# A change to a kernel

A Trainium2 kernel in Tile for eight cores. Each change is traced through the code before it is run; then its result is given, and at the end why.

## The inputs

From the reference program:

~~~python
D_MODEL = 2048
BATCH = 1
SEQ = 256
DEPTH = 1
SSM_EXPAND = 2
D_INNER = SSM_EXPAND * D_MODEL
SSM_HEAD_DIM = 64
SSM_HEADS = D_INNER // SSM_HEAD_DIM
SSM_GROUPS = 8
SSM_STATE = 128
SSM_CONV = 4
SSM_CHUNK = 128
SSM_GN = SSM_GROUPS * SSM_STATE
SSM_CONV_DIM = D_INNER + 2 * SSM_GN
ATTN_HEADS = 32
ATTN_KV_HEADS = 4
ATTN_HEAD_DIM = 64
ATTN_GROUP = ATTN_HEADS // ATTN_KV_HEADS
ATTN_WIDTH = ATTN_HEADS * ATTN_HEAD_DIM
KV_WIDTH = ATTN_KV_HEADS * ATTN_HEAD_DIM
WINDOW = 128
N_BRANCH = 2
D_FF = 5632
FFN_CONV = 3
NORM_EPS = 1e-5
IN_SPLITS = (D_INNER, D_INNER + SSM_CONV_DIM, D_INNER + SSM_CONV_DIM + SSM_HEADS,
             D_INNER + SSM_CONV_DIM + SSM_HEADS + ATTN_WIDTH,
             D_INNER + SSM_CONV_DIM + SSM_HEADS + ATTN_WIDTH + KV_WIDTH,
             D_INNER + SSM_CONV_DIM + SSM_HEADS + ATTN_WIDTH + 2 * KV_WIDTH)
IN_PROJ_DIM = D_INNER + SSM_CONV_DIM + SSM_HEADS + ATTN_WIDTH + 2 * KV_WIDTH + N_BRANCH * D_MODEL
def setup_float32(seed: int = 0) -> dict:
    key = jax.random.key(0)
    ks = jax.random.split(key, 20)
    f32 = jnp.float32
    L = DEPTH
    def nrm(k, shape, scale):
        return jax.random.normal(k, shape, f32) * scale
    dt0 = jnp.exp(jax.random.uniform(ks[5], (L, SSM_HEADS), f32, np.log(1e-3), np.log(1e-1)))
    dt_bias = dt0 + jnp.log(-jnp.expm1(-dt0))
    return {
        'x': nrm(ks[0], (BATCH, SEQ, D_MODEL), 1.0),
        'attn_norm_w': 1.0 + nrm(ks[1], (L, D_MODEL), 0.02),
        'w_in': nrm(ks[2], (L, D_MODEL, IN_PROJ_DIM), D_MODEL ** -0.5),
        'ssm_conv_w': nrm(ks[3], (L, SSM_CONV, SSM_CONV_DIM), SSM_CONV ** -0.5),
        'ssm_conv_b': nrm(ks[4], (L, SSM_CONV_DIM), 0.02),
        'dt_bias': dt_bias,
        'a_log': jnp.log(jax.random.uniform(ks[6], (L, SSM_HEADS), f32, 1.0, 16.0)),
        'd_skip': 1.0 + nrm(ks[7], (L, SSM_HEADS), 0.02),
        'ssm_norm_w': 1.0 + nrm(ks[8], (L, D_INNER), 0.02),
        'attn_sinks': nrm(ks[9], (L, ATTN_HEADS), 0.5),
        'w_ssm_out': nrm(ks[10], (L, D_INNER, D_MODEL), D_INNER ** -0.5),
        'w_attn_out': nrm(ks[11], (L, ATTN_WIDTH, D_MODEL), ATTN_WIDTH ** -0.5),
        'w_o': nrm(ks[12], (L, D_MODEL, D_MODEL), D_MODEL ** -0.5),
        'ffn_norm_w': 1.0 + nrm(ks[13], (L, D_MODEL), 0.02),
        'w_ffn_in': nrm(ks[14], (L, D_MODEL, 2 * D_FF), D_MODEL ** -0.5),
        'ffn_conv_w': nrm(ks[15], (L, FFN_CONV, D_FF), FFN_CONV ** -0.5),
        'ffn_conv_b': nrm(ks[16], (L, D_FF), 0.02),
        'w_ffn_out': nrm(ks[17], (L, D_FF, D_MODEL), D_FF ** -0.5),
        'final_norm_w': 1.0 + nrm(ks[18], (D_MODEL,), 0.02),
    }
def setup_float32(seed=0):
    import zlib
    import numpy as np
    out = dict(_drawn_inputs(seed))
    spreads = {}
    factors = {'attn_norm_w': 3.119,
     'ssm_conv_b': 3.874,
     'd_skip': 64.0,
     'ssm_norm_w': 5.382,
     'attn_sinks': 12.249,
     'ffn_norm_w': 3.886,
     'ffn_conv_b': 5.672,
     'final_norm_w': 8.07}
    for name, (base, spread) in spreads.items():
        noise = np.random.default_rng([zlib.crc32(name.encode()), seed]).standard_normal(out[name].shape)
        drawn = base * np.exp(spread * noise) if base else spread * noise
        out[name] = __import__('jax').numpy.asarray(drawn.astype(out[name].dtype))
    for name, factor in factors.items():
        out[name] = (out[name] * factor).astype(out[name].dtype)
    return out
def setup_inputs():
    return {k: jnp.asarray(v).astype(jnp.bfloat16) for k, v in setup_float32(0).items()}
~~~

## The kernel

This version passes the check below.

~~~python
import ml_dtypes
import numpy as np
import concourse.bass as bass
from concourse import mybir
BF = mybir.dt.bfloat16
F32 = mybir.dt.float32
ALU = mybir.AluOpType
ACT = mybir.ActivationFunctionType
AX = mybir.AxisListType
G8 = [list(range(8))]
EPS = 1e-5
BIG = 1.0e30
NUNITS = 9
T1 = 11
T2 = 8
HP = 264
def input_shard_spec():
    return {}
def kernel(tc, ins, outs):
    nc = tc.nc
    V, S, P, PE, SY = nc.vector, nc.scalar, nc.gpsimd, nc.tensor, nc.sync
    pid = nc.partition_id()
    x = ins["x"][0]
    w_in = ins["w_in"][0]
    fpool = tc.sbuf_pool(name="fixed", bufs=1)
    wpool = tc.sbuf_pool(name="wts", bufs=1)
    apool = tc.sbuf_pool(name="acts", bufs=1)
    pspool = tc.psum_pool(name="ps", bufs=1)
    man = tc.manual_schedule()
    with fpool as fp, wpool as wp, apool as ap, pspool as ps, man:
        def mm(shape, dt=F32):
            return ps.tile(shape, dt, tag="mm", bufs=4, name="mm")
        def aux(shape, dt=F32):
            return ps.tile(shape, dt, tag="aux", bufs=4, name="aux")
        at_all = fp.tile([128, 8, 2, 256], BF, name="at_all")
        y_all = [fp.tile([128, 8, 4, 128], BF, name=f"y_all{m}") for m in range(2)]
        mx_all = [fp.tile([128, 8, 2, 128], BF, name=f"mx_all{m}") for m in range(2)]
        h_all = [y_all[m][:].rearrange("p r a b -> p (r a b)")[:, 0:8 * HP].rearrange("p (r a) -> p r a", r=8) for m in range(2)]
        fin = h_all
        hid_x = fp.tile([128, 8, 4, 128], BF, name="hid_x")
        hid_a = [at_all[:].rearrange("p r a b -> p (r a b)").rearrange("p (r a b) -> p r a b", r=8, a=4), hid_x[:]]
        hid_b = [mx_all[m][:] for m in range(2)]
        shared = [at_all, hid_x] + y_all + mx_all
        with tc.collective(replica_groups=G8, shared_outs=[t[:] for t in shared], sems=15) as cc:
            body(tc, ins, outs, pid, cc, fp, wp, ap, mm, aux, at_all, y_all, mx_all, h_all, hid_a, hid_b, fin)
def body(tc, ins, outs, pid, cc, fp, wp, ap, mm, aux, at_all, y_all, mx_all, h_all, hid_a, hid_b, fin):
    nc = tc.nc
    V, S, P, PE, SY = nc.vector, nc.scalar, nc.gpsimd, nc.tensor, nc.sync
    x = ins["x"][0]
    w_in = ins["w_in"][0]
    sem = list(cc.sems)
    def gather(dst, src, i, pat):
        inc = cc.remote_dma_broadcast_einops(dst, src, remote_sem=sem[i], repeat=pat)
        cc.wait_inc(sem[i], inc, acquire=[dst])
    def a2a(dst, src, i, pat):
        inc = cc.remote_dma_broadcast_einops(dst, src, remote_sem=sem[i], rearrange=pat)
        cc.wait_inc(sem[i], inc, acquire=[dst])
    ident = fp.tile([128, 128], BF, name="ident")
    P.memset(ident[:], 0.0)
    P.affine_select(out=ident[:], in_=ident[:], pattern=[[-1, 128]], compare_op=ALU.not_equal, fill=1.0, base=0, channel_multiplier=1)
    mh = fp.tile([128, 2], F32, name="mh")
    P.memset(mh[:], -0.5)
    epst = fp.tile([128, 1], F32, name="epst")
    P.memset(epst[:], EPS)
    avg = fp.tile([128, 1], BF, name="avg")
    P.memset(avg[:], 1.0 / 2048.0)
    ones32 = fp.tile([128, 128], F32, name="ones32")
    P.memset(ones32[:], 1.0)
    identf_t = fp.tile([128, 128], F32, name="identf")
    identf = identf_t[:]
    P.memset(identf, 0.0)
    P.affine_select(out=identf, in_=identf, pattern=[[-1, 128]], compare_op=ALU.not_equal, fill=1.0, base=0, channel_multiplier=1)
    x_tok = fp.tile([128, 2, 2048], BF, tag="xs8", name="x_tok")
    pk_a = ap.tile([16, 128], BF, tag="t1k", bufs=T1, name="pk_a")
    S.dma_start(out=pk_a[:], in_=ins["attn_norm_w"][0].rearrange("(r p) -> r p", p=128))
    sm = fp.tile([128, 24], BF, name="sm")
    S.dma_start(out=sm[:, 0:8], in_=ins["dt_bias"][0][bass.ds(pid * 8, 8)].partition_broadcast(128))
    S.dma_start(out=sm[:, 8:16], in_=ins["a_log"][0][bass.ds(pid * 8, 8)].partition_broadcast(128))
    tbl = fp.tile([128, 2], F32, name="tbl")
    S.activation(out=tbl[:], in_=mh[:], func=ACT.Tanh)
    cw = ins["ssm_conv_w"][0]
    cb = ins["ssm_conv_b"][0]
    pk_c = ap.tile([5, 768], BF, tag="t2k", bufs=T2, name="pk_c")
    P.dma_start(out=pk_c[0:4, 0:512], in_=cw[:, bass.ds(pid * 512, 512)])
    P.dma_start(out=pk_c[0:4, 512:768].rearrange("k (b n) -> k b n", b=2),
                in_=cw[:, 4096:6144].rearrange("k (b n) -> k b n", b=2)[:, :, bass.ds(pid * 128, 128)])
    P.dma_start(out=pk_c[4:5, 0:512], in_=cb[bass.ds(pid * 512, 512)].unsqueeze(0))
    P.dma_start(out=pk_c[4:5, 512:768].rearrange("k (b n) -> k b n", b=2),
                in_=cb[4096:6144].rearrange("(k b n) -> k b n", k=1, b=2)[:, :, bass.ds(pid * 128, 128)])
    P.dma_start(out=sm[:, 16:20], in_=ins["attn_sinks"][0][bass.ds(pid * 4, 4)].partition_broadcast(128))
    with nc.allow_non_contiguous_dma(reason="tiny"):
        for hh in range(2):
            P.dma_start(out=sm[64 * hh:64 * hh + 64, 20:24],
                         in_=ins["d_skip"][0][bass.ds(pid * 8, 8)].rearrange("(j h) -> h j", h=2)[hh].partition_broadcast(64))
    slopes_np = np.exp2(-8.0 / 32 * np.arange(1, 33, dtype=np.float32)).astype(np.float32).reshape(8, 4)
    nsl = fp.tile([128, 4], F32, name="nsl")
    P.dma_start(out=nsl[:], in_=nc.inline_tensor(-slopes_np, name="negslopes")[bass.ds(pid, 1), :].rearrange("a b -> (a b)").partition_broadcast(128))
    cbf = fp.tile([128, 512], BF, name="cbf")
    tri, tgt, mneg = cbf[:, 0:128], cbf[:, 128:256], cbf[:, 256:384]
    ident2 = cbf[:, 384:512]
    P.memset(tri, 1.0)
    P.memset(tgt, 1.0)
    P.memset(mneg, 0.0)
    P.memset(ident2, 0.0)
    P.affine_select(out=tri, in_=tri, pattern=[[1, 128]], compare_op=ALU.is_ge, fill=0.0, base=0, channel_multiplier=-1)
    P.affine_select(out=tgt, in_=tgt, pattern=[[-1, 128]], compare_op=ALU.is_ge, fill=0.0, base=-1, channel_multiplier=1)
    P.affine_select(out=mneg, in_=mneg, pattern=[[1, 128]], compare_op=ALU.is_ge, fill=-BIG, base=0, channel_multiplier=-1)
    P.affine_select(out=ident2, in_=ident2, pattern=[[-1, 128]], compare_op=ALU.not_equal, fill=2.0, base=0, channel_multiplier=1)
    def unit(shape):
        return wp.tile(shape, BF, tag="wu", bufs=NUNITS, name="wu")
    recent = []
    def wload(out, in_, throttle=2):
        ins_ = SY.dma_start(out=out, in_=in_).ins
        if throttle and len(recent) >= throttle:
            tc.add_manual_dep(ins_, recent[-throttle].name,
                              mybir.DependencyInfo(mybir.DependencyClass.Sync, mybir.DependencyReason.DATA), reason="throttle")
        recent.append(ins_)
    def ld_cols(dst, dram, off, n, throttle=2):
        for k in range(2):
            wload(dst[:, 8 * k:8 * k + 8, :], dram[1024 * k:1024 * k + 1024, bass.ds(off, n)].rearrange("(k p) c -> p k c", p=128), throttle)
    def ld_unit(dram, off, n=256, throttle=2):
        t = unit([128, 16, 256])
        ld_cols(t, dram, off, n, throttle)
        return t
    wx = [unit([128, 8, 512]) for _ in range(2)]
    wdt = wp.tile([128, 16, 8], BF, name="wdt")
    for c in range(4):
        SY.dma_start(out=x_tok[:, :, bass.ts(c, 512)],
                     in_=x[:, bass.ts(c, 512)].rearrange("(m p) c -> p m c", p=128))
        if c == 3:
            with nc.allow_non_contiguous_dma(reason="8 dt columns"):
                SY.dma_start(out=wdt[:], in_=w_in[:, bass.ds(pid * 8 + 10240, 8)].rearrange("(k p) c -> p k c", p=128))
        SY.dma_start(out=wx[c // 2][:, 4 * (c % 2):4 * (c % 2) + 4, :], in_=w_in[512 * c:512 * c + 512, bass.ds(pid * 512 + 4096, 512)].rearrange("(k p) c -> p k c", p=128))
    wq = ld_unit(w_in, pid * 256 + 10304, throttle=0)
    wkv = wp.tile([128, 16, 128], BF, name="wkv")
    pid2 = pid // 2
    for i in range(2):
        SY.dma_start(out=wkv[:, :, 64 * i:64 * i + 64], in_=w_in[:, bass.ds(pid2 * 64 + (12352 + 256 * i), 64)].rearrange("(k p) c -> p k c", p=128))
    wbc = unit([128, 16, 256])
    for i in range(2):
        SY.dma_start(out=wbc[:, :, bass.ts(i, 128)], in_=w_in[:, bass.ds(pid * 128 + (8192 + 1024 * i), 128)].rearrange("(k p) c -> p k c", p=128))
    wz = [ld_unit(w_in, pid * 512, throttle=0)]
    wz.append(ld_unit(w_in, pid * 512 + 256, throttle=0))
    wg = [ld_unit(w_in, pid * 256 + (12864 + 2048 * i), throttle=3) for i in range(2)]
    pk_n = ap.tile([6, 128], BF, tag="t1k", bufs=T1, name="pk_n")
    SY.dma_start(out=pk_n[0:4, :], in_=ins["ssm_norm_w"][0][bass.ds(pid * 512, 512)].rearrange("(r p) -> r p", p=128))
    SY.dma_start(out=pk_n[4:6, :], in_=ins["ffn_norm_w"][0][bass.ds(pid * 256, 256)].rearrange("(r p) -> r p", p=128))
    pk_f = ap.tile([4, 704], BF, tag="t2k", bufs=T2, name="pk_f")
    SY.dma_start(out=pk_f[0:3, :], in_=ins["ffn_conv_w"][0][:, bass.ds(pid * 704, 704)])
    SY.dma_start(out=pk_f[3:4, :], in_=ins["ffn_conv_b"][0][bass.ds(pid * 704, 704)].unsqueeze(0))
    wso = []
    for i in range(2):
        wso.append(ld_unit(ins["w_ssm_out"][0][2048 * i:2048 * i + 2048, :], pid * 256, throttle=3))
    wat = ld_unit(ins["w_attn_out"][0], pid * 256, throttle=3)
    fw = fp.tile([128, 256], BF, name="fw")
    SY.dma_start(out=fw[:], in_=ins["final_norm_w"][bass.ds(pid * 256, 256)].partition_broadcast(128))
    wo = unit([128, 16, 256])
    wfi = ins["w_ffn_in"][0]
    wfo_d = ins["w_ffn_out"][0]
    pending = []
    def later(dst, src):
        pending.append((dst, src))
    def issue(n, after=None, width=2):
        for _ in range(min(n, len(pending))):
            dst, src = pending.pop(0)
            wload(dst, src, width)
            if after is not None:
                tc.add_manual_dep(recent[-1], after.ins.name,
                                  mybir.DependencyInfo(mybir.DependencyClass.Sync, mybir.DependencyReason.DATA), reason="gate")
    def later_cols(t, o, off, n):
        for k in range(2):
            later(t[:, 8 * k:8 * k + 8, o:o + n], wfi[1024 * k:1024 * k + 1024, bass.ds(pid * 704 + off, n)].rearrange("(k p) c -> p k c", p=128))
    fg0 = unit([128, 16, 256])
    fgx = [unit([128, 8, 512]) for _ in range(2)]
    fv0 = unit([128, 16, 256])
    fvx = [unit([128, 10, 384]), unit([128, 6, 384])]
    wfo = [unit([128, 16, 256]) for _ in range(3)]
    def later_rows(dst, k0, n, off, w):
        later(dst, wfi[128 * k0:128 * (k0 + n), bass.ds(pid * 704 + off, w)].rearrange("(k p) c -> p k c", p=128))
    for k in range(2):
        later(wo[:, 8 * k:8 * k + 8, :], ins["w_o"][0][1024 * k:1024 * k + 1024, bass.ds(pid * 256, 256)].rearrange("(k p) c -> p k c", p=128))
    later_rows(fgx[0][:, :, 448:512], 0, 8, 5632 + 640, 64)
    later_rows(fgx[1][:, :, 448:512], 8, 8, 5632 + 640, 64)
    for k0, n in ((0, 4), (4, 4), (8, 8)):
        later_rows(fg0[:, k0:k0 + n, :], k0, n, 0, 256)
    for k0, n in ((0, 8), (8, 4), (12, 4)):
        later_rows(fv0[:, k0:k0 + n, :], k0, n, 5632, 256)
    for u in range(2):
        for k in range(2):
            later_rows(fgx[u][:, 4 * k:4 * k + 4, 0:448], 8 * u + 4 * k, 4, 256, 448)
    for u, n in ((0, 5), (1, 3)):
        for k in range(2):
            later_rows(fvx[u][:, n * k:n * k + n, :], 10 * u + n * k, n, 5632 + 256, 384)
    def gate_w(i, k):
        if i < 2:
            return fg0[:, k, 128 * i:128 * i + 128]
        return fgx[k // 8][:, k % 8, 128 * i - 256:128 * i - 128]
    def value_w(i, k):
        if i < 2:
            return fv0[:, k, 128 * i:128 * i + 128]
        return fvx[k // 10][:, k % 10, 128 * i - 256:128 * i - 128]
    wfo_r = wfo_d.rearrange("(r k) c -> k r c", r=8)
    for i in range(5):
        later(wfo[i // 2][:, 8 * (i % 2):8 * (i % 2) + 8, :], wfo_r[128 * i:128 * i + 128, :, bass.ds(pid * 256, 256)])
    wft = wfo[2][:, 8:12, :].rearrange("p a c -> p (a c)").rearrange("p (r c) -> p r c", r=8)
    for f in range(2):
        later(wft[64 * f:64 * f + 64, :, :], wfo_r[640:704, :, bass.ds(pid * 256 + 128 * f, 128)])
    issue(1, width=3)
    def warm(n):
        t = aux([128, 4, 128])
        for _ in range(n):
            PE.matmul(t[:], lhsT=ident[:], rhs=ident[:].unsqueeze(1).to_broadcast([128, 4, 128]), start=True, stop=True, skip_group_check=True)
    warm(4)
    anw = fp.tile([128, 16], F32, name="anw")
    pt = aux([128, 16], BF)
    PE.transpose(pt[:], pk_a[:], ident[0:16, 0:16])
    V.tensor_copy(anw[:], pt[:])
    xT = fp.tile([128, 16, 256], BF, tag="xt8", name="xT")
    ss = fp.tile([128, 2, 4], F32, name="ss")
    scr_t = ap.tile([128, 2, 512], BF, tag="j8", name="scr_t")
    pf0 = [mm([128, 256]) for _ in range(4)]
    def x_square(c):
        S.activation(out=scr_t[:, 0, :], in_=x_tok[:, 0, bass.ts(c, 512)], func=ACT.Square, accum_out=ss[:, 0, c:c + 1])
        V.scalar_tensor_tensor(out=scr_t[:, 1, :], in0=x_tok[:, 1, bass.ts(c, 512)], scalar=1.0, in1=x_tok[:, 1, bass.ts(c, 512)], op0=ALU.mult, op1=ALU.mult, accum_out=ss[:, 1, c:c + 1])
    def x_chunk(c):
        if c == 3:
            x_square(c)
        for j in range(4 * c, 4 * c + 4):
            p = aux([128, 256], BF)
            for m in range(2):
                PE.transpose(p[:, bass.ts(m, 128)], x_tok[:, m, bass.ts(j, 128)], ident[:])
            if j % 2 == 0:
                V.tensor_scalar(xT[:, j, :], p[:], anw[:, j:j + 1], None, ALU.mult)
            else:
                S.activation(out=xT[:, j, :], in_=p[:], func=ACT.Copy, scale=anw[:, j:j + 1])
        if c < 3:
            x_square(c)
    def x_mm(c, fs):
        for f in fs:
            for k in range(4 * c, 4 * c + 4):
                PE.matmul(pf0[f][:], lhsT=wx[k // 8][:, k % 8, bass.ts(f, 128)], rhs=xT[:, k, :], start=(k == 0), stop=(k == 15))
    x_chunk(0)
    for c in range(3):
        x_mm(c, (0, 1))
        x_chunk(c + 1)
        x_mm(c, (2, 3))
    x_own = fp.tile([128, 2, 256], BF, name="x_own")
    rt = fp.tile([128, 2], F32, name="rt")
    V.tensor_reduce(rt[:], ss[:], AX.X, ALU.add)
    V.tensor_scalar(rt[:], rt[:], 1.0 / 2048.0, EPS, ALU.mult, ALU.add)
    P.tensor_tensor(rt[:], rt[:], mh[:], ALU.pow)
    dg = ap.tile([128, 2, 128], F32, tag="t1k", bufs=T1, name="dg")
    for m in range(2):
        V.tensor_scalar(dg[:, m, :], identf, rt[:, m:m + 1], None, ALU.mult)
    def feat(w, c0, src=None, mid=None):
        src = xT if src is None else src
        p = mm([128, 256])
        for k in range(16):
            if k == 8 and mid is not None:
                mid()
            PE.matmul(p[:], lhsT=w[:, k, c0:c0 + 128], rhs=src[:, k, :], start=(k == 0), stop=(k == 15))
        return p
    pdt = aux([128, 2, 8])
    for m in range(2):
        for k in range(16):
            PE.matmul(pdt[:, m, :], lhsT=xT[:, k, bass.ts(m, 128)], rhs=wdt[:, k, :], start=(k == 0), stop=(k == 15))
    smf = fp.tile([128, 24], F32, name="smf")
    V.tensor_copy(smf[:, 0:16], sm[:, 0:16])
    cpr = fp.tile([128, 6, 5], F32, name="cpr")
    pt = aux([128, 6, 8], BF)
    for i in range(6):
        PE.transpose(pt[:, i, 0:5], pk_c[:, bass.ts(i, 128)], ident[0:5, 0:5])
    V.tensor_scalar(cpr[:], pt[:, :, 0:5], 0.5, None, ALU.mult)
    prb = aux([128, 256])
    for m in range(2):
        PE.matmul(prb[:, bass.ts(m, 128)], lhsT=ones32[:], rhs=dg[:, m, :], start=True, stop=True)
    rbc = fp.tile([128, 256], F32, name="rbc")
    S.copy(rbc[:], prb[:])
    P.tensor_copy(x_own[:], x_tok[:, :, bass.ds(pid * 256, 256)])
    x_mm(3, range(4))
    pre = fp.tile([128, 6, 260], BF, name="pre")
    P.memset(pre[:, :, 0:4], 0.0)
    def evict_pre(i, p):
        V.tensor_tensor(pre[:, i, 4:260], p[:], rbc[:], ALU.mult)
    evict_pre(0, pf0[0])
    evict_pre(1, pf0[1])
    xN = fp.tile([128, 16, 256], BF, tag="xs8", name="xN")
    def norm_x(eng, j):
        eng.tensor_tensor(xN[:, 4 * j:4 * j + 4, :], xT[:, 4 * j:4 * j + 4, :], rbc[:].unsqueeze(1).to_broadcast([128, 4, 256]), ALU.mult)
    for j in range(4):
        norm_x(P, j)
    sd = fp.tile([128, 4, 256], F32, name="sd")
    dist_t = fp.tile([128, 256], F32, name="dist")
    dist = dist_t[:]
    P.iota(dist, [[-1, 256]], base=128, channel_multiplier=1, allow_small_or_imprecise_dtypes=True)
    P.affine_select(out=dist, in_=dist, pattern=[[-1, 256]], compare_op=ALU.is_ge, fill=BIG, base=128, channel_multiplier=1)
    P.affine_select(out=dist, in_=dist, pattern=[[1, 256]], compare_op=ALU.is_ge, fill=BIG, base=-1, channel_multiplier=-1)
    for h in range(4):
        P.tensor_scalar(sd[:, h, :], dist, nsl[:, h:h + 1], None, ALU.mult)
    xf = fp.tile([128, 6, 256], BF, name="xf")
    def conv_taps(ii):
        cs = []
        for i in ii:
            c = ap.tile([128, 256], F32, tag="t1k", bufs=T1, name="cv")
            S.activation(out=c[:], in_=pre[:, i, 4:260], func=ACT.Identity, scale=cpr[:, i, 3:4], bias=cpr[:, i, 4:5])
            cs.append(c)
        for k in (2, 1, 0):
            for i, c in zip(ii, cs):
                V.scalar_tensor_tensor(out=c[:], in0=pre[:, i, 1 + k:257 + k], scalar=cpr[:, i, k:k + 1], in1=c[:], op0=ALU.mult, op1=ALU.add)
        return cs
    def conv_silu(ii, cs):
        ths = []
        for i, c in zip(ii, cs):
            th = ap.tile([128, 256], F32, tag="t1k", bufs=T1, name="th")
            S.activation(out=th[:], in_=c[:], func=ACT.Tanh)
            ths.append(th)
        for i, c, th in zip(ii, cs, ths):
            V.scalar_tensor_tensor(out=xf[:, i, :], in0=th[:], scalar=1.0, in1=c[:], op0=ALU.add, op1=ALU.mult)
    def conv(ii):
        conv_silu(ii, conv_taps(ii))
    qT = fp.tile([128, 2, 256], BF, name="qT")
    def q_tile(i):
        p = feat(wq, 128 * i)
        V.scalar_tensor_tensor(out=qT[:, i, :], in0=p[:], scalar=0.125, in1=rbc[:], op0=ALU.mult, op1=ALU.mult)
    ea = fp.tile([128, 8], F32, name="ea")
    S.activation(out=ea[:], in_=smf[:, 8:16], func=ACT.Exp)
    dtx = fp.tile([128, 2, 8], F32, name="dtx")
    for m in range(2):
        V.scalar_tensor_tensor(out=dtx[:, m, :], in0=pdt[:, m, :], scalar=rt[:, m:m + 1], in1=smf[:, 0:8], op0=ALU.mult, op1=ALU.add)
    dta = fp.tile([128, 2, 8], F32, name="dta")
    V.scalar_tensor_tensor(out=dta[:], in0=dtx[:], scalar=-1.0, in1=dtx[:], op0=ALU.mult, op1=ALU.max)
    c01 = conv_taps((0, 1))
    S.activation(out=dta[:], in_=dta[:], func=ACT.Exp, scale=-1.0)
    S.activation(out=dta[:], in_=dta[:], func=ACT.Ln, bias=1.0)
    evict_pre(2, pf0[2])
    evict_pre(3, pf0[3])
    dt = fp.tile([128, 2, 8], F32, name="dt")
    V.scalar_tensor_tensor(out=dt[:], in0=dtx[:], scalar=0.0, in1=dta[:], op0=ALU.max, op1=ALU.add)
    nad = fp.tile([128, 2, 8], BF, name="nad")
    ad = fp.tile([128, 2, 8], BF, name="ad")
    for m in range(2):
        V.tensor_tensor(nad[:, m, :], dt[:, m, :], ea[:], ALU.mult)
    V.tensor_scalar(ad[:], nad[:], -1.0, None, ALU.mult)
    adb = fp.tile([128, 512], BF, name="adb")
    P.tensor_copy(adb[:].rearrange("p (h d) -> p h d", d=64), ad[:, 1, :].unsqueeze(2).to_broadcast([128, 8, 64]))
    c23 = conv_taps((2, 3))
    conv_silu((0, 1), c01)
    q_tile(0)
    conv_silu((2, 3), c23)
    q_tile(1)
    zs = fp.tile([128, 4, 256], BF, name="zs")
    def z_tile(i):
        z_evict(i, feat(wz[i // 2], 128 * (i % 2), xN))
    def z_evict(i, p):
        zt = ap.tile([128, 256], F32, tag="t1k", bufs=T1, name="zt")
        S.activation(out=zt[:], in_=p[:], func=ACT.Tanh, scale=0.5)
        V.scalar_tensor_tensor(out=zs[:, i, :], in0=zt[:], scalar=1.0, in1=p[:], op0=ALU.add, op1=ALU.mult)
    gth = fp.tile([128, 4, 256], BF, name="gth")
    def g_tile(i, mid=None):
        p = feat(wg[i // 2], 128 * (i % 2), xN, mid)
        S.activation(out=gth[:, i, :], in_=p[:], func=ACT.Tanh, scale=0.5)
    def g_half(i, m, mid=None):
        p = mm([128, 128])
        for k in range(16):
            if k == 8 and mid is not None:
                mid()
            PE.matmul(p[:], lhsT=wg[i // 2][:, k, 128 * (i % 2):128 * (i % 2) + 128], rhs=xN[:, k, bass.ts(m, 128)], start=(k == 0), stop=(k == 15))
        S.activation(out=gth[:, i, bass.ts(m, 128)], in_=p[:], func=ACT.Tanh, scale=0.5)
    lgt = ap.tile([128, 4, 384], F32, tag="j8", name="lgt")
    at_mine = fp.tile([128, 2, 256], BF, name="at_mine")
    prs, dens = [], []
    def scores(qb):
        nk = 128 if qb == 0 else 256
        lg = lgt[:, :, 128 * qb:128 * qb + nk]
        for e in range(2):
            psc = aux([128, 2, nk])
            for j in range(2):
                PE.matmul(psc[:, j, :], lhsT=qT[64 * e:64 * e + 64, j, bass.ts(qb, 128)], rhs=kT[64 * e:64 * e + 64, 0:nk], start=True, stop=True, skip_group_check=True)
            V.tensor_tensor(lg.rearrange("p (j e) n -> p e j n", e=2)[:, e], psc[:],
                            sd[:].rearrange("p (j e) n -> p e j n", e=2)[:, e, :, 256 - nk:256], ALU.add)
    sms = []
    def softmax_v(qb):
        nk = 128 if qb == 0 else 256
        lg = lgt[:, :, 128 * qb:128 * qb + nk]
        mx = ap.tile([128, 4], F32, name=f"mx{qb}")
        V.tensor_reduce(mx[:], lg, AX.X, ALU.max)
        nm = ap.tile([128, 4], F32, name=f"nm{qb}")
        V.tensor_tensor(nm[:], mx[:], smf[:, 16:20], ALU.max)
        sk = ap.tile([128, 4], F32, name=f"sk{qb}")
        V.tensor_tensor(sk[:], smf[:, 16:20], nm[:], ALU.subtract)
        V.tensor_scalar(nm[:], nm[:], -1.0, None, ALU.mult)
        sms.append((nm, sk))
    def softmax_s(qb):
        nk = 128 if qb == 0 else 256
        lg = lgt[:, :, 128 * qb:128 * qb + nk]
        nm, sk = sms[qb]
        S.activation(out=sk[:], in_=sk[:], func=ACT.Exp)
        pr = ap.tile([128, 4, nk], BF, tag="t2k", bufs=T2, name=f"pr{qb}")
        den = ap.tile([128, 4], F32, name=f"den{qb}")
        for h in range(4):
            S.activation(out=pr[:, h, :], in_=lg[:, h, :], func=ACT.Exp, bias=nm[:, h:h + 1], accum_out=den[:, h:h + 1])
        prs.append(pr)
        dens.append((den, sk))
    def softmax_b(qb):
        nk = 128 if qb == 0 else 256
        pr, (den, sk) = prs[qb], dens[qb]
        V.tensor_tensor(den[:], den[:], sk[:], ALU.add)
        V.reciprocal(den[:], den[:])
        (P if qb == 0 else V).tensor_tensor(pr[:], pr[:], den[:].unsqueeze(2).to_broadcast([128, 4, nk]), ALU.mult)
    def pv_T(qb):
        pTs = []
        for b in range(qb + 1):
            pT = aux([128, 4, 128], BF)
            for h in range(4):
                PE.transpose(pT[:, h, :], prs[qb][:, h, bass.ts(b, 128)], ident[:])
            pTs_b = ap.tile([128, 4, 128], BF, tag="t2k", bufs=T2, name=f"pT{qb}{b}")
            S.copy(pTs_b[:], pT[:])
            pTs.append(pTs_b)
        return pTs
    def pv(qb, pTs):
        po = aux([128, 2, 128])
        for hh in range(2):
            for b in range(qb + 1):
                PE.matmul(po[64 * hh:64 * hh + 64, :, :], lhsT=vtok[:, b, :],
                          rhs=pTs[b][:].rearrange("p (j e) l -> p e j l", e=2)[:, hh],
                          start=(b == 0), stop=(b == qb))
        V.tensor_copy(at_mine[:, :, bass.ts(qb, 128)], po[:])
    y_mine = [fp.tile([128, 4, 128], BF, name=f"y_mine{m}") for m in range(2)]
    ygs = [ap.tile([128, 4, 128], F32, tag="t2k", bufs=T2, name=f"yg{m}") for m in range(2)]
    sqs = [ap.tile([128, 4, 128], BF, tag="t1k", bufs=T1, name=f"sq{m}") for m in range(2)]
    def y_stat(m):
        pss = aux([128, 1])
        for j in range(4):
            PE.matmul(pss[:], lhsT=sqs[m][:, j, :], rhs=avg[:], start=(j == 0), stop=(j == 3))
        return rstd_diag(pss[:], 0.5)
    def rstd_diag(ms, scale):
        st = ap.tile([128, 1], F32, tag="st", bufs=2, name="st")
        V.tensor_scalar(st[:], ms, EPS, None, ALU.add)
        P.tensor_tensor(st[:], st[:], mh[:, 0:1], ALU.pow)
        dgh = ap.tile([128, 128], F32, tag="t1k", bufs=T1, name="dgh")
        V.tensor_scalar(dgh[:], identf, st[:], scale, ALU.mult, ALU.mult)
        return dgh
    def spread(dgh):
        pr2 = aux([128, 128])
        PE.matmul(pr2[:], lhsT=ones32[:], rhs=dgh[:], start=True, stop=True)
        rh = ap.tile([128, 128], F32, tag="rh", bufs=2, name="rh")
        S.copy(rh[:], pr2[:])
        return rh
    def y_out(m, dgh):
        yr = spread(dgh)
        for j in range(4):
            V.scalar_tensor_tensor(out=y_mine[m][:, j, :], in0=ygs[m][:, j, :], scalar=nrm[:, j:j + 1], in1=yr[:], op0=ALU.mult, op1=ALU.mult)
        gather(y_all[m][:], y_mine[m][:], 1 + m, "R p a b -> S p R a b")
    xdt = [fp.tile([128, 8, 64], BF, name=f"xdt{m}") for m in range(2)]
    def x_tokens(m):
        px = aux([128, 4, 128], BF)
        for j in range(4):
            PE.transpose(px[:, j, :], xf[:, j, bass.ts(m, 128)], ident[:])
        V.tensor_tensor(xdt[m][:], px[:].rearrange("p j (h d) -> p (j h) d", h=2),
                        dt[:, m, :].unsqueeze(2).to_broadcast([128, 8, 64]), ALU.mult)
    kT = fp.tile([128, 256], BF, name="kT")
    vT = ap.tile([128, 256], BF, tag="t1k", bufs=T1, name="vT")
    p = feat(wkv, 0)
    V.tensor_tensor(vT[64:128, :], p[64:128, :], rbc[64:128, :], ALU.mult)
    V.tensor_tensor(kT[0:64, :], p[0:64, :], rbc[0:64, :], ALU.mult)
    S.copy(kT[64:128, :], kT[0:64, :])
    x_tokens(0)
    x_tokens(1)
    Ls = [ap.tile([128, 8, 128], BF, tag="t2k", bufs=T2, name=f"L{m}") for m in range(2)]
    Ms = [ap.tile([128, 8, 128], BF, tag="t2k", bufs=T2, name=f"M{m}") for m in range(2)]
    def decay(m, hf):
        pg = aux([128, 4, 128])
        PE.matmul(pg[:], lhsT=ident[:], rhs=mneg.unsqueeze(1).to_broadcast([128, 4, 128]), start=True, stop=True, skip_group_check=True)
        PE.matmul(pg[:], lhsT=tri, rhs=nad[:, m, bass.ts(hf, 4)].unsqueeze(2).to_broadcast([128, 4, 128]), start=False, stop=True, skip_group_check=True)
        for h4 in range(4):
            h = hf * 4 + h4
            PE.matmul(pg[:, h4, :], lhsT=ad[:, m, h:h + 1].to_broadcast([128, 128]), rhs=tri, start=False, stop=True, skip_group_check=True)
        S.activation(out=Ls[m][:, bass.ts(hf, 4), :], in_=pg[:], func=ACT.Exp)
    def m_mult(m, hf):
        P.tensor_tensor(Ms[m][:, bass.ts(hf, 4), :], Ls[m][:, bass.ts(hf, 4), :], cbT[:, m, :].unsqueeze(1).to_broadcast([128, 4, 128]), ALU.mult)
    def y_diag(m):
        py = aux([128, 4, 128])
        for j in range(4):
            PE.matmul(py[:, j, :], lhsT=dgd[:, j, :], rhs=xf[:, j, bass.ts(m, 128)], start=(j == 0), stop=True, skip_group_check=True)
        for j in range(4):
            for hh in range(2):
                h = 2 * j + hh
                PE.matmul(py[64 * hh:64 * hh + 64, j, :], lhsT=xdt[m][:, h, :], rhs=Ms[m][:, h, :], start=False, stop=True, skip_group_check=True)
        return py
    vtok = fp.tile([128, 2, 64], BF, name="vtok")
    pt = aux([128, 2, 64], BF)
    for m in range(2):
        PE.transpose(pt[:, m, :], vT[64:128, bass.ts(m, 128)], ident[64:128, 64:128])
    V.tensor_copy(vtok[:], pt[:])
    pa = aux([128, 8])
    PE.matmul(pa[:], lhsT=tgt, rhs=ad[:, 0, :], start=True, stop=True)
    dst8 = fp.tile([128, 8], F32, name="dst8")
    S.activation(out=dst8[:], in_=pa[:], func=ACT.Exp)
    evict_pre(4, feat(wbc, 0))
    V.tensor_copy(smf[:, 16:24], sm[:, 16:24])
    scores(0)
    c4 = conv_taps((4,))
    decay(0, 0)
    decay(0, 1)
    softmax_v(0)
    conv_silu((4,), c4)
    evict_pre(5, feat(wbc, 128))
    c5 = conv_taps((5,))
    softmax_s(0)
    xs = fp.tile([128, 8, 64], BF, name="xs")
    P.tensor_tensor(xs[:], xdt[0][:], dst8[:].unsqueeze(2).to_broadcast([128, 8, 64]), ALU.mult)
    p = feat(wz[0], 0, xN)
    conv_silu((5,), c5)
    z_evict(0, p)
    softmax_b(0)
    scores(1)
    decay(1, 0)
    decay(1, 1)
    cbT = fp.tile([128, 3, 128], BF, name="cbT")
    pcb = aux([128, 3, 128])
    for i, (sb, lb) in enumerate(((0, 0), (1, 1), (0, 1))):
        PE.matmul(pcb[:, i, :], lhsT=xf[:, 4, bass.ts(sb, 128)], rhs=xf[:, 5, bass.ts(lb, 128)], start=True, stop=True, skip_group_check=True)
    V.tensor_copy(cbT[:], pcb[:])
    m_mult(0, 0)
    m_mult(0, 1)
    softmax_v(1)
    z_tile(1)
    dgd = fp.tile([128, 4, 128], BF, name="dgd")
    for j in range(4):
        V.tensor_scalar(dgd[:, j, :], ident[:], smf[:, 20 + j:21 + j], None, ALU.mult)
    pcr = aux([128, 4, 128])
    pe1 = aux([128, 4, 128])
    for j in range(4):
        PE.matmul(pcr[:, j, :], lhsT=xs[:, 2 * j:2 * j + 2, :], rhs=cbT[:, 2, :], start=True, stop=True, skip_group_check=True)
        PE.matmul(pe1[:, j, :], lhsT=adb[:, bass.ts(j, 128)], rhs=tri, start=True, stop=True, skip_group_check=True)
    e1 = ap.tile([128, 4, 128], F32, tag="t2k", bufs=T2, name="e1")
    S.activation(out=e1[:], in_=pe1[:], func=ACT.Exp)
    yo = ap.tile([128, 4, 128], F32, tag="t2k", bufs=T2, name="yo")
    V.tensor_tensor(yo[:], pcr[:], e1[:], ALU.mult)
    softmax_s(1)
    m_mult(1, 0)
    m_mult(1, 1)
    t0 = pv_T(0)
    softmax_b(1)
    z_tile(2)
    nrm = fp.tile([128, 6], F32, name="nrm")
    fpr = fp.tile([128, 6, 4], F32, name="fpr")
    pt = aux([128, 8, 8], BF)
    PE.transpose(pt[:, 7, 0:6], pk_n[:], ident[0:6, 0:6])
    for i in range(6):
        n = 128 if i < 5 else 64
        PE.transpose(pt[0:n, i, 0:4], pk_f[:, 128 * i:128 * i + n], ident[0:4, 0:4])
    V.tensor_copy(nrm[:, 0:4], pt[:, 7, 0:4])
    V.tensor_scalar(nrm[:, 4:6], pt[:, 7, 4:6], 0.5, None, ALU.mult)
    V.tensor_copy(fpr[:, 0:5, :], pt[:, 0:5, 0:4])
    V.tensor_copy(fpr[0:64, 5, :], pt[0:64, 5, 0:4])
    z_tile(3)
    pv(0, t0)
    py = y_diag(0)
    V.tensor_tensor(ygs[0][:], py[:], zs[:, :, 0:128], ALU.mult)
    S.activation(out=sqs[0][:], in_=ygs[0][:], func=ACT.Square)
    t1 = pv_T(1)
    py = y_diag(1)
    V.tensor_tensor(yo[:], yo[:], py[:], ALU.add)
    V.tensor_tensor(ygs[1][:], yo[:], zs[:, :, 128:256], ALU.mult)
    S.activation(out=sqs[1][:], in_=ygs[1][:], func=ACT.Square)
    keep = []
    def send_at():
        pv(1, t1)
        keep.append(y_stat(0))
        gather(at_all[:], at_mine[:], 0, "R p a b -> S p R a b")
    g_tile(0, send_at)
    d1 = y_stat(1)
    y_out(0, keep[0])
    g_tile(1, lambda: y_out(1, d1))
    g_half(2, 0)
    g_half(3, 0)
    t1k = lambda name, shape=(128, 128), d=F32: ap.tile(list(shape), d, tag="t1k", bufs=T1, name=name)
    mxm = [t1k("mxm", (128, 2, 128), BF) for m in range(2)]
    t1s = [[None] * 2, [None] * 2]
    t2s = [[None] * 2, [None] * 2]
    def gates(k, loads, last, width=2):
        for k0, n in loads:
            if k == k0:
                issue(n, last, 3 if n == 100 else width)
    def att(m, f, loads=(), width=2):
        pA = mm([128, 128])
        for k in range(16):
            last = PE.matmul(pA[:], lhsT=wat[:, k, bass.ts(f, 128)], rhs=at_all[:, k // 2, k % 2, bass.ts(m, 128)], start=(k == 0), stop=(k == 15))
            gates(k, loads, last, width)
        t1s[m][f] = t1k("t1")
        V.scalar_tensor_tensor(out=t1s[m][f][:], in0=gth[:, 2 + f, bass.ts(m, 128)], scalar=1.0, in1=pA[:], op0=ALU.add, op1=ALU.mult)
    def ssm(m, f, loads=()):
        pS = mm([128, 128])
        for k in range(32):
            last = PE.matmul(pS[:], lhsT=wso[k // 16][:, k % 16, bass.ts(f, 128)], rhs=y_all[m][:, k // 4, k % 4, :], start=(k == 0), stop=(k == 31))
            gates(k, loads, last)
        t2s[m][f] = t1k("t2")
        V.scalar_tensor_tensor(out=t2s[m][f][:], in0=gth[:, f, bass.ts(m, 128)], scalar=1.0, in1=pS[:], op0=ALU.add, op1=ALU.mult)
    def mix(m, f):
        V.tensor_tensor(mxm[m][:, f, :], t1s[m][f][:], t2s[m][f][:], ALU.add)
        if f == 1:
            gather(mx_all[m][:], mxm[m][:], 3 + m, "R p a b -> S p R a b")
    rms = []
    def res(m):
        hm = t1k("hm", (128, HP), BF)
        hb16 = fp.tile([128, 2, 128], BF, name=f"hb16_{m}")
        P.memset(hm[:, 256:HP], 0.0)
        pq = aux([128, 2])
        sq2s = []
        for f in range(2):
            pO = mm([128, 128])
            PE.matmul(pO[:], lhsT=x_own[:, m, bass.ts(f, 128)], rhs=ident2, start=True, stop=False)
            for k in range(16):
                PE.matmul(pO[:], lhsT=wo[:, k, bass.ts(f, 128)], rhs=mx_all[m][:, k // 2, k % 2, :], start=False, stop=(k == 15))
            sq2 = t1k("sq2", (128, 128), BF)
            S.activation(out=sq2[:], in_=pO[:], func=ACT.Square, scale=0.5)
            V.tensor_scalar(hm[:, bass.ts(f, 128)], pO[:], nrm[:, 4 + f:5 + f], None, ALU.mult)
            S.activation(out=hb16[:, f, :], in_=pO[:], func=ACT.Copy, scale=0.5)
            sq2s.append(sq2)
        rms.append(hb16)
        def send():
            for f in range(2):
                PE.matmul(pq[:, f:f + 1], lhsT=sq2s[f][:], rhs=avg[:], start=True, stop=True, skip_group_check=True)
            V.tensor_copy(hm[:, 256:258], pq[:])
            gather(h_all[m], hm[:], 5 + m, "R p a -> S p R a")
        return send
    att(0, 0, ((0, 4),), 4)
    att(0, 1)
    ssm(0, 0)
    mix(0, 0)
    ssm(0, 1)
    mix(0, 1)
    ssm(1, 0, ((12, 4),))
    ssm(1, 1)
    res(0)()
    g_half(2, 1)
    att(1, 0, ((0, 100),))
    mix(1, 0)
    g_half(3, 1)
    att(1, 1)
    mix(1, 1)
    gpre = fp.tile([128, 6, 258], F32, tag="xt8", name="gpre")
    P.memset(gpre[:, :, 0:2], 0.0)
    gh = fp.tile([128, 2, 2, 6, 128], BF, tag="dg6", name="gh")
    hT = [gh[:, 1, m] for m in range(2)]
    def ffn_tile(m, w, i):
        p = mm([128, 128])
        for k in range(16):
            last = PE.matmul(p[:], lhsT=w(i, k), rhs=h_all[m][:, k // 2, bass.ts(k % 2, 128)], start=(k == 0), stop=(k == 15))
            if k == 0:
                issue(100, last, 3)
        return p
    def ffn_rstd(m):
        s8 = ap.tile([128, 1], F32, name="s8", bufs=2)
        V.tensor_reduce(s8[:], h_all[m][:, :, 256:258], AX.XY, ALU.add)
        return rstd_diag(s8[:], 1.0)
    def ffn_pre(m, i, p, rh):
        n = 128 if i < 5 else 64
        V.tensor_tensor(gpre[0:n, i, 2 + 128 * m:130 + 128 * m], p[0:n, :], rh[0:n, :], ALU.mult)
    def ffn_conv(m, ii, rh):
        o = 128 * m
        cs = []
        for i in ii:
            n = 128 if i < 5 else 64
            c1 = t1k("c1")
            S.activation(out=c1[0:n, :], in_=gpre[0:n, i, 2 + o:130 + o], func=ACT.Identity, scale=fpr[0:n, i, 2:3], bias=fpr[0:n, i, 3:4])
            cs.append(c1)
        for k in (1, 0):
            for i, c1 in zip(ii, cs):
                n = 128 if i < 5 else 64
                V.scalar_tensor_tensor(out=c1[0:n, :], in0=gpre[0:n, i, k + o:128 + k + o], scalar=fpr[0:n, i, k:k + 1], in1=c1[0:n, :], op0=ALU.mult, op1=ALU.add)
        for i, c1 in zip(ii, cs):
            n = 128 if i < 5 else 64
            lo = 0 if i < 5 else 64
            gr = gh[:, 0, m, i, :]
            S.activation(out=gr[lo:lo + n, :], in_=c1[0:n, :], func=ACT.Gelu)
            P.tensor_tensor(gr[lo:lo + n, :], gr[lo:lo + n, :], rh[lo:lo + n, :], ALU.mult)
    def ffn_hid(m, i, p):
        lo = 0 if i < 5 else 64
        V.tensor_tensor(hT[m][lo:128, i, :], p[lo:128, :], gh[lo:128, 0, m, i, :], ALU.mult)
    def send_hid(m, part):
        if part == 0:
            gather(hid_a[m], hT[m][:, 0:4, :], 7 + 2 * m, "R p a b -> S p R a b")
        else:
            gather(hid_b[m], hT[m][:, 4:6, :], 8 + 2 * m, "R p a b -> S p R a b")
    fos = []
    for m in range(2):
        fo = fp.tile([128, HP], BF, name=f"fo{m}")
        P.memset(fo[:, 256:HP], 0.0)
        fos.append(fo)
    s2s = [fp.tile([128, 2], F32, name=f"s2_{m}") for m in range(2)]
    scq = [fp.tile([128, 128], BF, name=f"scq{i}") for i in range(2)]
    def send_out(m, pf, f):
        sc = scq[f]
        fo = fos[m]
        V.tensor_tensor(fo[:, bass.ts(f, 128)], pf[f][:], fw[:, bass.ts(f, 128)], ALU.mult)
        S.activation(out=sc[:], in_=pf[f][:], func=ACT.Square, accum_out=s2s[m][:, f:f + 1])
        if f == 1:
            V.tensor_copy(fo[:, 256:258], s2s[m][:])
        lo, hi = (0, 128) if f == 0 else (128, HP)
        gather(fin[m][:, :, lo:hi], fo[:, lo:hi], 11 + 2 * m + f, "R p a -> S p R a")
    def ffn_out(m):
        def hid(r, i):
            return hid_a[m][:, r, i, :] if i < 4 else hid_b[m][:, r, i - 4, :]
        pf = [mm([128, 128]) for _ in range(2)]
        for f in range(2):
            PE.matmul(pf[f][:], lhsT=rms[m][:, f, :], rhs=ident[:], start=True, stop=False)
        def main(f):
            for i in range(5):
                for r in range(8):
                    PE.matmul(pf[f][:], lhsT=hid(r, i), rhs=wfo[i // 2][:, 8 * (i % 2) + r, bass.ts(f, 128)], start=False, stop=(i == 4 and r == 7 and f == 1))
        main(0)
        for r in range(8):
            for f in range(2):
                lo = 64 * f
                PE.matmul(pf[f][:], lhsT=hid(r, 5)[lo:lo + 64, :], rhs=wft[lo:lo + 64, r, :], start=False, stop=(r == 7 and f == 0))
        send_out(m, pf, 0)
        main(1)
        return pf
    def finish(m):
        r1 = ap.tile([128, 1], F32, name="r1", bufs=2)
        V.tensor_reduce(r1[:], fin[m][:, :, 256:258], AX.XY, ALU.add)
        S.activation(out=r1[:], in_=r1[:], func=ACT.Sqrt, scale=1.0 / 2048.0, bias=epst[:])
        V.reciprocal(r1[:], r1[:])
        ob = (ap.tile([128, 8, 256], BF, tag="j8", name="ob0") if m == 0 else fp.tile([128, 16, 256], BF, tag="xs8", name="ob1"))
        dst = outs[0][0, bass.ts(m, 128), :].rearrange("p (r c) -> p r c", r=8)
        for lo, hi in ((0, 2), (2, 5)):
            V.tensor_scalar(ob[:, lo:hi, :], fin[m][:, lo:hi, 0:256], r1[:], None, ALU.mult)
            SY.dma_start(out=dst[:, lo:hi, :], in_=ob[:, lo:hi, :])
        S.activation(out=ob[:, 5:8, :], in_=fin[m][:, 5:8, 0:256], func=ACT.Copy, scale=r1[:])
        S.dma_start(out=dst[:, 5:8, :], in_=ob[:, 5:8, :])
    def gt(m, i):
        return ffn_tile(m, gate_w, i)
    def vt(m, i):
        return ffn_tile(m, value_w, i)
    def ffn_start(m):
        d = ffn_rstd(m)
        p0, p1 = gt(m, 0), gt(m, 1)
        rh = spread(d)
        ffn_pre(m, 0, p0, rh)
        ffn_pre(m, 1, p1, rh)
        return rh
    def ffn_last(m, p5):
        ffn_hid(m, 3, vt(m, 3))
        send_hid(m, 0)
        ffn_hid(m, 5, p5)
        S.copy(hT[m][0:64, 5, :], hT[m][64:128, 5, :])
        ffn_hid(m, 4, vt(m, 4))
        send_hid(m, 1)
    rh0 = ffn_start(0)
    v0, v1 = vt(0, 0), vt(0, 1)
    ffn_conv(0, (0, 1), rh0)
    ffn_hid(0, 0, v0)
    ffn_hid(0, 1, v1)
    send = res(1)
    p2 = gt(0, 2)
    send()
    p3 = gt(0, 3)
    ffn_pre(0, 2, p2, rh0)
    ffn_pre(0, 3, p3, rh0)
    p4, p5 = gt(0, 4), gt(0, 5)
    ffn_conv(0, (2, 3), rh0)
    ffn_pre(0, 4, p4, rh0)
    ffn_pre(0, 5, p5, rh0)
    rh1 = ffn_start(1)
    v2 = vt(0, 2)
    ffn_conv(0, (4, 5), rh0)
    ffn_hid(0, 2, v2)
    ffn_last(0, p5)
    v0, v1 = vt(1, 0), vt(1, 1)
    ffn_conv(1, (0, 1), rh1)
    p2, p3 = gt(1, 2), gt(1, 3)
    ffn_hid(1, 0, v0)
    ffn_hid(1, 1, v1)
    ffn_pre(1, 2, p2, rh1)
    ffn_pre(1, 3, p3, rh1)
    p4, p5 = gt(1, 4), gt(1, 5)
    ffn_conv(1, (2, 3), rh1)
    ffn_pre(1, 4, p4, rh1)
    ffn_pre(1, 5, p5, rh1)
    v2 = vt(1, 2)
    ffn_conv(1, (4, 5), rh1)
    ffn_hid(1, 2, v2)
    ffn_last(1, p5)
    S.activation(out=tbl[:], in_=ones32[:, 0:2], func=ACT.Sqrt)
    send_out(0, ffn_out(0), 1)
    pf = ffn_out(1)
    finish(0)
    send_out(1, pf, 1)
    finish(1)
~~~

## The check

Each version is built for the chip and then run in the instruction-level simulator with its race detector on. The run must end, and the outputs must be finite and agree with the reference within bounds. A version can fail by a data race, a semaphore race, a deadlock, NaN or inf, wrong values, a read of memory that it has not written, or a refusal by the build. The simulator fills memory that was never written with NaN and refuses most reads of bytes that still belong to an earlier tile. Tile gives a tile its slot at its first write; tiles of one tag take their slots in the order in which the code first writes them, while other ready work may be reordered; a deadlock over slots is found when the kernel is built. The race detector takes semaphore waits and drains, with what follows from them, as order. Queue order serves between TensorE's matmuls and transposes, except in the row-tile case below; on another engine it does not order a compute instruction's write after an earlier compute instruction's read, whatever the distance. It also counts as data races, when nothing orders them, two engines on one PSUM bank and 32-partition quadrant, reads included; two matmuls from different row tiles of one tiling mode into one bank and quadrant; and two Pool instructions in which different Q7 cores both read or both write the same 16 partitions, the cores being counted from each operand's start partition. A wait on an engine's compute instruction covers its earlier compute instructions. Most reads of SBUF or PSUM bytes last written under another tensor's name are refused, padding included.

## Change 1, to the kernel above

~~~diff
--- before.py
+++ after.py
@@ -40,10 +40,11 @@
         hid_x = fp.tile([128, 8, 4, 128], BF, name="hid_x")
         hid_a = [at_all[:].rearrange("p r a b -> p (r a b)").rearrange("p (r a b) -> p r a b", r=8, a=4), hid_x[:]]
         hid_b = [mx_all[m][:] for m in range(2)]
-        shared = [at_all, hid_x] + y_all + mx_all
+        fst = [fp.tile([128, 8, 4], F32, name=f"fst{m}") for m in range(2)]
+        shared = [at_all, hid_x] + y_all + mx_all + fst
         with tc.collective(replica_groups=G8, shared_outs=[t[:] for t in shared], sems=15) as cc:
-            body(tc, ins, outs, pid, cc, fp, wp, ap, mm, aux, at_all, y_all, mx_all, h_all, hid_a, hid_b, fin)
-def body(tc, ins, outs, pid, cc, fp, wp, ap, mm, aux, at_all, y_all, mx_all, h_all, hid_a, hid_b, fin):
+            body(tc, ins, outs, pid, cc, fp, wp, ap, mm, aux, at_all, y_all, mx_all, h_all, hid_a, hid_b, fin, fst)
+def body(tc, ins, outs, pid, cc, fp, wp, ap, mm, aux, at_all, y_all, mx_all, h_all, hid_a, hid_b, fin, fst):
     nc = tc.nc
     V, S, P, PE, SY = nc.vector, nc.scalar, nc.gpsimd, nc.tensor, nc.sync
     x = ins["x"][0]
@@ -684,22 +685,23 @@
             gather(hid_a[m], hT[m][:, 0:4, :], 7 + 2 * m, "R p a b -> S p R a b")
         else:
             gather(hid_b[m], hT[m][:, 4:6, :], 8 + 2 * m, "R p a b -> S p R a b")
-    fos = []
+    fos = [fp.tile([128, 256], BF, name=f"fo{m}") for m in range(2)]
+    s2s = [fp.tile([128, 4], F32, name=f"s2_{m}") for m in range(2)]
     for m in range(2):
-        fo = fp.tile([128, HP], BF, name=f"fo{m}")
-        P.memset(fo[:, 256:HP], 0.0)
-        fos.append(fo)
-    s2s = [fp.tile([128, 2], F32, name=f"s2_{m}") for m in range(2)]
+        P.memset(s2s[m][:], 0.0)
     scq = [fp.tile([128, 128], BF, name=f"scq{i}") for i in range(2)]
     def send_out(m, pf, f):
-        sc = scq[f]
         fo = fos[m]
-        V.tensor_tensor(fo[:, bass.ts(f, 128)], pf[f][:], fw[:, bass.ts(f, 128)], ALU.mult)
-        S.activation(out=sc[:], in_=pf[f][:], func=ACT.Square, accum_out=s2s[m][:, f:f + 1])
+        cl = bass.ts(f, 128)
+        V.tensor_tensor(fo[:, cl], pf[f][:], fw[:, cl], ALU.mult)
+        S.activation(out=scq[f][:], in_=pf[f][:], func=ACT.Square, scale=2048.0 ** -0.5, accum_out=s2s[m][:, f:f + 1])
+        sm_i = sem[11 + 2 * m + f]
+        inc = cc.remote_dma_broadcast_einops(fin[m][:, :, cl], fo[:, cl], remote_sem=sm_i, repeat="R p a -> S p R a")
+        got = [fin[m][:, :, cl]]
         if f == 1:
-            V.tensor_copy(fo[:, 256:258], s2s[m][:])
-        lo, hi = (0, 128) if f == 0 else (128, HP)
-        gather(fin[m][:, :, lo:hi], fo[:, lo:hi], 11 + 2 * m + f, "R p a -> S p R a")
+            inc += cc.remote_dma_broadcast_einops(fst[m][:], s2s[m][:], remote_sem=sm_i, repeat="R p a -> S p R a")
+            got.append(fst[m][:])
+        cc.wait_inc(sm_i, inc, acquire=got)
     def ffn_out(m):
         def hid(r, i):
             return hid_a[m][:, r, i, :] if i < 4 else hid_b[m][:, r, i - 4, :]
@@ -720,16 +722,18 @@
         return pf
     def finish(m):
         r1 = ap.tile([128, 1], F32, name="r1", bufs=2)
-        V.tensor_reduce(r1[:], fin[m][:, :, 256:258], AX.XY, ALU.add)
-        S.activation(out=r1[:], in_=r1[:], func=ACT.Sqrt, scale=1.0 / 2048.0, bias=epst[:])
-        V.reciprocal(r1[:], r1[:])
+        V.tensor_reduce(r1[:], fst[m][:, :, 0:2], AX.XY, ALU.add)
+        P.tensor_scalar(r1[:], r1[:], EPS, -0.5, ALU.add, ALU.pow)
         ob = (ap.tile([128, 8, 256], BF, tag="j8", name="ob0") if m == 0 else fp.tile([128, 16, 256], BF, tag="xs8", name="ob1"))
         dst = outs[0][0, bass.ts(m, 128), :].rearrange("p (r c) -> p r c", r=8)
-        for lo, hi in ((0, 2), (2, 5)):
-            V.tensor_scalar(ob[:, lo:hi, :], fin[m][:, lo:hi, 0:256], r1[:], None, ALU.mult)
-            SY.dma_start(out=dst[:, lo:hi, :], in_=ob[:, lo:hi, :])
-        S.activation(out=ob[:, 5:8, :], in_=fin[m][:, 5:8, 0:256], func=ACT.Copy, scale=r1[:])
-        S.dma_start(out=dst[:, 5:8, :], in_=ob[:, 5:8, :])
+        def part(eng, lo, hi):
+            if eng is S:
+                S.activation(out=ob[:, lo:hi, :], in_=fin[m][:, lo:hi, 0:256], func=ACT.Copy, scale=r1[:])
+            else:
+                V.tensor_scalar(ob[:, lo:hi, :], fin[m][:, lo:hi, 0:256], r1[:], None, ALU.mult)
+        def store(q, lo, hi):
+            q.dma_start(out=dst[:, lo:hi, :], in_=ob[:, lo:hi, :])
+        return part, store
     def gt(m, i):
         return ffn_tile(m, gate_w, i)
     def vt(m, i):
@@ -783,9 +787,18 @@
     ffn_conv(1, (4, 5), rh1)
     ffn_hid(1, 2, v2)
     ffn_last(1, p5)
-    S.activation(out=tbl[:], in_=ones32[:, 0:2], func=ACT.Sqrt)
     send_out(0, ffn_out(0), 1)
     pf = ffn_out(1)
-    finish(0)
+    part, store = finish(0)
+    part(V, 0, 4)
+    store(SY, 0, 4)
+    part(S, 4, 8)
     send_out(1, pf, 1)
-    finish(1)
+    store(S, 4, 8)
+    part, store = finish(1)
+    part(V, 0, 2)
+    store(SY, 0, 2)
+    part(S, 2, 4)
+    store(S, 2, 4)
+    part(V, 4, 8)
+    store(SY, 4, 8)
~~~

### Trace

1. The diff, in order.
   - Adds `fst` for m = 0, 1, F32 [128, 8, 4], in pool `fp`. It joins `shared` and is passed to `body`.
   - `fos` becomes [128, 256] BF without a memset. `s2s` becomes [128, 4] F32 with a Pool memset.
   - `send_out` scales the Square by `2048.0 ** -0.5`. It sends `fo[:, cl]` to `fin[m][:, :, cl]`. For f == 1 it also sends `s2s[m]` to `fst[m]` on the same semaphore, with one wait on the summed increment.
   - `finish` reduces `fst[m][:, :, 0:2]`, finishes on Pool with add and pow, and returns `part` and `store`.
   - The tail drops the Sqrt warm-up on `tbl`, and interleaves parts and stores around `send_out(1, pf, 1)`.

2. Space, in bytes per partition, each tile padded to 32.
   - `wp`: 9 × 8192 + 256 + 4096 = 78080.
   - `fp` before the change: shared buffers 40960; `ident` to `identf` 1376; `xs8` 8192; `sm`, `tbl`, `nsl`, `cbf` 1152; `fw` 512; `anw`, `xt8`, `ss`, `x_own`, `rt` 9344; `smf` to `qT` 13600; `ea` to `adb` 1312; `zs` to `fpr` 12960; `hb16` 1024; `gh` 6144; `fo` 1088; `s2` 64; `scq` 512. Sum 98240.
   - `ap`: 11264 + 16384 + 6144 + 1024, plus 448 for the small ones, = 35264.
   - The total is 211584. The change adds 2 × 128 for `fst` and takes 2 × 32 from `fo`, giving 211776. The Trainium skill's SBUF page gives about 208 KiB usable, 212992. It fits with about 1,200 to spare.

3. Who writes the source bytes? For f = 0, `V.tensor_tensor(fo[:, cl], ...)` writes columns 0..127 and the send reads 0..127. For f = 1 both use 128..255. The old padding 256..263 is no longer sent, so the lost memset leaves no unwritten read. `s2s[m]` columns 2 and 3 come from `P.memset(s2s[m][:], 0.0)`. Columns 0 and 1 come from the two `accum_out` writes, and the f = 1 send follows both in code. The old tile had no memset and was right, so the accumulator output does not depend on prior content. All 16 bytes of the source are written.

4. Who writes the received bytes? "R p a -> S p R a" with a = 4 gives 128 × 8 × 4, the shape of `fst[m]`, so each rank r fills `[:, r, 0:4]`. The reduce reads `[:, :, 0:2]`: 16 values, all delivered. Its name is `fst`, so no aliasing arises. `fin` remains a view of `y_all[m]`; columns 0..255 are delivered in two halves, and nobody now reads 256..257 from the final pass. No stale FFN statistic can leak into `r1`.

5. Semaphores: can the wait on `sem[11 + 2 * m + f]` be met by the wrong increments? The indices are 11, 12, 13, 14, the last of 15, and each is used by one call. For f = 1 two broadcasts target one semaphore. The Trainium skill's DMA page warns that with two DMAs in flight on one semaphore, a wait sized for the first can pass on the second's early counts. Here the code adds, `inc += cc.remote_dma_broadcast_einops(...)`, and issues a single `cc.wait_inc(sm_i, inc, acquire=got)`. A wait at the full sum needs every increment of both DMAs from every sender; no partial threshold exists. `got` lists both `fin[m][:, :, cl]` and `fst[m][:]`, so the reduce and the parts are both behind it.

6. Can a remote write overtake a local reader? `fst[m]` has one remote write per run and no earlier use, so nothing is overwritten. For columns 0..255 of `fin[m]` the last earlier readers are the FFN matmuls on `h_all[m]`. A core's `send_out(m, pf, 0)` follows its `main(0)`, which consumes `hid_a[m]` and `hid_b[m]` from all ranks. A rank sends its part 1 after `vt(m, 4)`, its last value tile, and all gate tiles precede that. Its `h_all[m]` reads are therefore over. The new range is a subset of the old one, with columns 256..263 dropped.

7. Arithmetic: the Square with the scale gives x²/2048 per element. Two column blocks on eight ranks sum to the mean over 2048. `P.tensor_scalar(r1[:], r1[:], EPS, -0.5, ALU.add, ALU.pow)` gives (mean + eps)^-0.5, equal to the former sqrt and reciprocal. The statistic travels as F32 instead of BF, so it loses less. `fw` multiplies only `fo`, while the Square reads `pf`, so the weight stays out of the statistic.

8. Is the Pool instruction legal? `r1` is a [128, 1] F32 SBUF tile, so Pool touches no PSUM. Pool already runs `pow` in `tensor_tensor` and `tensor_scalar` with a multiply. The immediate form of pow is new in this kernel; the Trainium skill does not say anything against it, and no printed line refuses it. The order V reduce, Pool in place, then V or ACT scale follows from accesses to the tracked tile `r1`.

9. Does the new tail hang? On every core, `send_out(0, ., 0)`, `send_out(0, ., 1)` and `send_out(1, ., 0)` precede `finish(0)`. Waiting there for `fst[0]` depends only on sends that each core has issued before it waits. Pool's `r1` step, V's part 0:4 and ACT's part 4:8 may hold back `send_out(1, pf, 1)`, but no core needs that send to finish m = 0. The chain is acyclic. Holding `pf` adds no `mm` tile.

10. Output coverage: m = 0 scales and stores ranks 0..3 and 4..7; m = 1 does 0..1, 2..3 and 4..7. Each store has the same bounds as its part. `ob0` is 8 × 256 × 2 = 4096 bytes in the 6144-byte `j8` slot, whose `lgt` readers are long finished. `ob1` uses 8 of 16 rows and only those are read. `store(S, 4, 8)` comes after `send_out(1, pf, 1)`, but its source is still the first `ob`, because `part, store` are rebound only later. The closures keep their own `m`, `ob`, `dst` and `r1`.

11. The removed Sqrt leaves `tbl` written once and unread, and `epst` set but unread; neither feeds a result. Square and Copy need no special table, since the Trainium skill's ScalarE page lists cheap functions in every set.

12. Weighing: no fault was followed to a failure. The riskiest new access is the reduce of `fst[m]`, which arrives by a second DMA on a shared semaphore. It is closed by `inc +=` with `cc.wait_inc(sm_i, inc, acquire=got)`. Residual doubt lies in the immediate pow on Pool and the margin of about 1,200 bytes. A pass is forecast.

Verdict before the run: it passes the check (chance of passing: 86 in 100).

### Result

The version was refused by the build.

~~~text
AssertionError: tensor_scalar on nc.gpsimd: op0=add and op1=pow must each be one of bypass, add, subtract, mult, max, min, is_equal, is_gt, is_ge, is_le, is_lt, the Pool engine's TENSOR_SCALAR op set (neuron-cc: NCC_IXCG966 "Instruction engine check failed (Pool)"; a bit-vector op pair is a Vector-engine-only form there, NCC_IBIR766). not_equal and the bit-vector ops run on nc.vector.tensor_scalar; divide, pow, mod and abs_max on neither engine's tensor_scalar
~~~

## Trying a fix

The message refuses a `tensor_scalar` on `nc.gpsimd` with op0=add and op1=pow, because pow is outside the Pool engine's TENSOR_SCALAR op set. The only such call is the one the change added in `finish`: `P.tensor_scalar(r1[:], r1[:], EPS, -0.5, ALU.add, ALU.pow)`. Step 8 of the trace let it through. The older Pool pow calls are all `tensor_tensor` with `mh` as exponent, and the other Pool `tensor_scalar`, for `sd`, uses mult alone. Moving the call to `V` would not help, since the message bars pow from either engine's `tensor_scalar`. A repair must supply (mean + EPS)^-0.5. The printed form in `rstd_diag` does that: add EPS on `V`, then `P.tensor_tensor` with `mh[:, 0:1]`, which holds -0.5. No other printed call has the slip.

~~~diff
--- before.py
+++ after.py
@@ -724,5 +724,6 @@
         r1 = ap.tile([128, 1], F32, name="r1", bufs=2)
         V.tensor_reduce(r1[:], fst[m][:, :, 0:2], AX.XY, ALU.add)
-        P.tensor_scalar(r1[:], r1[:], EPS, -0.5, ALU.add, ALU.pow)
+        V.tensor_scalar(r1[:], r1[:], EPS, None, ALU.add)
+        P.tensor_tensor(r1[:], r1[:], mh[:, 0:1], ALU.pow)
         ob = (ap.tile([128, 8, 256], BF, tag="j8", name="ob0") if m == 0 else fp.tile([128, 16, 256], BF, tag="xs8", name="ob1"))
         dst = outs[0][0, bass.ts(m, 128), :].rearrange("p (r c) -> p r c", r=8)
~~~

Both calls repeat forms that the passing kernel builds and runs in `rstd_diag`, on [128, 1] F32 operands, so the refusal should go. No tile is added, and `mh` is a fixed tile never rewritten after its memset. The accesses to `r1` order V, Pool and the scaling parts. What remains is what the refusal may have hidden: the trace's margin of about 1,200 bytes, and the two broadcasts on one semaphore, whose increments are summed before one wait. A pass is likely. Chance of passing: 88 in 100.

The patched version passed the check.

The run confirms that the refused call was the only obstacle under the check; the separate statistic, its summed wait and the new tail passed with it, though the patched version was not run on a chip. The patch cures the fault for the check. It gives up only the fusion of add and pow, at the price of one more `V` instruction, and keeps the rest of the change. No other place needs mending.

## Why change 1 failed

The deciding rule is the one that the build's message states: an ALU op is legal per instruction form and engine, so an op that builds in one form may be refused in another. Of the pair, add is in the set and pow is not, so pow alone is refused; no shape, value or order of events enters.

Before the change `finish` kept to that rule. It used the ScalarE Sqrt with `bias=epst[:]`, then `V.reciprocal`, and needed no pow.

On a chip. The build refuses this version, so no program exists and nothing reaches a chip.

The trace in hindsight. Step 8 went wrong. It reached the right line and noted that "The immediate form of pow is new in this kernel", then closed on "no printed line refuses it": the absence of a rule stood in for a check. It also merged two instructions, citing `pow` in `tensor_tensor` and a multiply in `tensor_scalar` as if together they made pow legal in `tensor_scalar`.

The printed code held a hint, though not the rule. Every pow in the passing kernel takes its exponent from `mh`, and `rstd_diag` spends a separate `V.tensor_scalar` on EPS before it. One `V.tensor_scalar` with add and pow would have done both there, which hints that the fused form was unavailable. It is only a hint about Pool: `y_stat` hands `rstd_diag` a PSUM operand, which Pool could not read in any form.

Step 9 is right that V's and ACT's parts "may hold back" the last send. `cc.wait_inc` holds no engine by itself, but the reduce and the parts access the acquired buffers and so wait for the count, and the work of `send_out(1, pf, 1)` that follows them on V and ACT waits behind them. Step 7's arithmetic is right and holds for the patched version, which adds the same EPS before the same power. Step 11 goes further than its source, which names copy but not Square among the functions in every set; the refusal does not turn on that.

To carry over. When a change moves an ALU op into another instruction form, check that op against the op set of that form on that engine: here `pow` builds in Pool `tensor_tensor` but in no `tensor_scalar`.
